# Scheduling of the mixer's tail: ScalarE order around the gate SiLU and final-state evacuation, and the depth of the early start on the output projection

A Trainium2 kernel in raw Bass, reviewed for correctness before it was run.

## The reference

~~~python
import math
import jax, jax.numpy as jnp
from jax import lax
import numpy as np
D_MODEL = 1024
BATCH = 1
SEQ = 256
DEPTH = 2
DEC_BATCH = 8
DEC_SEQ = 1
PAST_LEN = 2048
PAGE_SIZE = 128
N_EVEN = (DEPTH + 1) // 2
N_ODD = DEPTH // 2
SSD_HEAD_DIM = 64
SSD_HEADS = 16
D_SSD = SSD_HEADS * SSD_HEAD_DIM
SSD_GROUPS = 4
SSD_HEADS_PER_GROUP = SSD_HEADS // SSD_GROUPS
SSD_STATE = 128
SSD_CONV = 4
SSD_CHUNK = 128
SSD_CONV_DIM = D_SSD + 2 * SSD_GROUPS * SSD_STATE
DT_MIN = 0.001
DT_MAX = 0.1
GMLP_CHUNK = 128
GMLP_GROUPS = 8
D_GMLP = D_MODEL
GMLP_GROUP_DIM = D_GMLP // GMLP_GROUPS
IN_DIM = D_SSD + SSD_CONV_DIM + SSD_HEADS + 2 * D_GMLP
MIX_DIM = D_SSD + D_GMLP
D_CONF = D_MODEL
CONF_KERNEL = 31
D_FF = 2816
N_EXPERTS = 8
TOP_K = 2
RMS_EPS = 1e-6
LN_EPS = 1e-5
kernel_name = "hybrid_ssd_gmlp_conformer_moe_step"
def rmsnorm(x, g):
    xf = x.astype(jnp.float32)
    y = xf * lax.rsqrt(jnp.mean(xf * xf, axis=-1, keepdims=True) + RMS_EPS)
    return (y * g.astype(jnp.float32)).astype(x.dtype)
def layernorm(x, g, b):
    xf = x.astype(jnp.float32)
    mu = jnp.mean(xf, axis=-1, keepdims=True)
    var = jnp.mean(jnp.square(xf - mu), axis=-1, keepdims=True)
    y = (xf - mu) * lax.rsqrt(var + LN_EPS) * g.astype(jnp.float32) + b.astype(jnp.float32)
    return y.astype(x.dtype)
def pad_len(a, new_len):
    return jnp.pad(a, [(0, 0), (0, new_len - a.shape[1])] + [(0, 0)] * (a.ndim - 2))
def causal_dwconv(x, buf, w, b):
    xp = jnp.concatenate([buf.astype(x.dtype), x], axis=1)
    y = lax.conv_general_dilated(xp, w[:, None, :].astype(x.dtype), window_strides=(1,), padding='VALID',
                                 dimension_numbers=('NWC', 'WIO', 'NWC'), feature_group_count=x.shape[-1])
    return y + b.astype(x.dtype), xp[:, xp.shape[1] - (w.shape[0] - 1):]
def segsum(a):
    t = a.shape[-1]
    cs = jnp.cumsum(a, axis=-1)
    seg = cs[..., :, None] - cs[..., None, :]
    return jnp.where(jnp.tril(jnp.ones((t, t), dtype=bool)), seg, -jnp.inf)
def ssd_chunked(xdt, a_dt, bm, cm, init_state):
    bsz, L = xdt.shape[:2]
    t = min(L, SSD_CHUNK)
    nc = -(-L // t)
    lp = nc * t
    xc = pad_len(xdt, lp).reshape(bsz, nc, t, SSD_GROUPS, SSD_HEADS_PER_GROUP, SSD_HEAD_DIM)
    ac = pad_len(a_dt, lp).reshape(bsz, nc, t, SSD_GROUPS, SSD_HEADS_PER_GROUP).transpose(0, 3, 4, 1, 2)
    bc = pad_len(bm, lp).reshape(bsz, nc, t, SSD_GROUPS, SSD_STATE)
    cc = pad_len(cm, lp).reshape(bsz, nc, t, SSD_GROUPS, SSD_STATE)
    a_cs = jnp.cumsum(ac, axis=-1)
    decay_in = jnp.exp(segsum(ac))
    cb = jnp.einsum('bclgn,bcsgn->bcgls', cc, bc)
    y_diag = jnp.einsum('bcgls,bgrcls,bcsgrp->bclgrp', cb, decay_in, xc)
    decay_to_end = jnp.exp(a_cs[..., -1:] - a_cs)
    chunk_states = jnp.einsum('bclgn,bgrcl,bclgrp->bcgrpn', bc, decay_to_end, xc)
    chunk_states = jnp.concatenate([init_state[:, None], chunk_states], axis=1)
    a_last = jnp.pad(a_cs[..., -1], [(0, 0), (0, 0), (0, 0), (1, 0)])
    decay_chunk = jnp.exp(segsum(a_last))
    states = jnp.einsum('bgrzc,bcgrpn->bzgrpn', decay_chunk, chunk_states)
    prev_states, final_state = states[:, :-1], states[:, -1]
    y_off = jnp.einsum('bclgn,bcgrpn,bgrcl->bclgrp', cc, prev_states, jnp.exp(a_cs))
    y = (y_diag + y_off).reshape(bsz, lp, SSD_GROUPS, SSD_HEADS_PER_GROUP, SSD_HEAD_DIM)[:, :L]
    return y, final_state
def gated_group_rmsnorm(y, z, g):
    bsz, L, _ = y.shape
    yf = y.astype(jnp.float32) * jax.nn.silu(z.astype(jnp.float32))
    yg = yf.reshape(bsz, L, SSD_GROUPS, D_SSD // SSD_GROUPS)
    yg = yg * lax.rsqrt(jnp.mean(yg * yg, axis=-1, keepdims=True) + RMS_EPS)
    return (yg.reshape(bsz, L, D_SSD) * g.astype(jnp.float32)).astype(z.dtype)
def chunk_gmlp(u, v, ln_g, ln_b, w_s, b_s):
    u = jax.nn.gelu(u)
    v = layernorm(jax.nn.gelu(v), ln_g, ln_b)
    bsz, L, _ = v.shape
    t = min(L, GMLP_CHUNK)
    nc = -(-L // t)
    lp = nc * t
    vp = pad_len(v, lp).reshape(bsz, nc, t, GMLP_GROUPS, GMLP_GROUP_DIM)
    ws = jnp.where(jnp.tril(jnp.ones((t, t), dtype=bool)), w_s[:, :t, :t], 0.0).astype(v.dtype)
    mixed = jnp.einsum('gij,bcjgd->bcigd', ws, vp) + b_s[:, :t].T.astype(v.dtype)[None, None, :, :, None]
    mixed = mixed.reshape(bsz, lp, D_GMLP)[:, :L]
    return u * mixed, v
def swiglu(h, wg, wu, wd):
    return (jax.nn.silu(h @ wg) * (h @ wu)) @ wd
def moe_swiglu(h, router, wg, wu, wd):
    logits = (h @ router).astype(jnp.float32)
    top_v, top_i = lax.top_k(logits, TOP_K)
    gates = jax.nn.softmax(top_v, axis=-1)
    out = jnp.zeros_like(h)
    for e in range(N_EXPERTS):
        gate_e = jnp.sum(jnp.where(top_i == e, gates, 0.0), axis=-1)[..., None].astype(h.dtype)
        out = out + gate_e * swiglu(h, wg[e], wu[e], wd[e])
    return out
def even_mixer(h, ssm_state, conv_buf, p, i):
    bsz, L, _ = h.shape
    f32 = jnp.float32
    proj = h @ p['w_in_even'][i]
    s1 = D_SSD
    s2 = s1 + SSD_CONV_DIM
    s3 = s2 + SSD_HEADS
    s4 = s3 + D_GMLP
    z, xbc, dt_raw, u, v = jnp.split(proj, [s1, s2, s3, s4], axis=-1)
    xbc, new_buf = causal_dwconv(xbc, conv_buf, p['ssd_conv_w'][i], p['ssd_conv_b'][i])
    xbc = jax.nn.silu(xbc)
    xs, bm, cm = jnp.split(xbc, [D_SSD, D_SSD + SSD_GROUPS * SSD_STATE], axis=-1)
    xs = xs.astype(f32).reshape(bsz, L, SSD_GROUPS, SSD_HEADS_PER_GROUP, SSD_HEAD_DIM)
    bm = bm.astype(f32).reshape(bsz, L, SSD_GROUPS, SSD_STATE)
    cm = cm.astype(f32).reshape(bsz, L, SSD_GROUPS, SSD_STATE)
    dt = jax.nn.softplus(dt_raw.astype(f32) + p['ssd_dt_bias'][i].astype(f32))
    dt = dt.reshape(bsz, L, SSD_GROUPS, SSD_HEADS_PER_GROUP)
    a = -jnp.exp(p['ssd_a_log'][i].astype(f32)).reshape(SSD_GROUPS, SSD_HEADS_PER_GROUP)
    init = ssm_state.astype(f32).reshape(bsz, SSD_GROUPS, SSD_HEADS_PER_GROUP, SSD_HEAD_DIM, SSD_STATE)
    y, final = ssd_chunked(xs * dt[..., None], dt * a, bm, cm, init)
    d_skip = p['ssd_d'][i].astype(f32).reshape(SSD_GROUPS, SSD_HEADS_PER_GROUP)[:, :, None]
    y = (y + d_skip * xs).reshape(bsz, L, D_SSD)
    y = gated_group_rmsnorm(y, z, p['ssd_norm'][i])
    g_out, v_rows = chunk_gmlp(u, v, p['gmlp_ln_g'][i], p['gmlp_ln_b'][i], p['gmlp_w_s'][i], p['gmlp_b_s'][i])
    mix = jnp.concatenate([y, g_out], axis=-1) @ p['w_out_even'][i]
    new_state = final.reshape(bsz, SSD_HEADS, SSD_HEAD_DIM, SSD_STATE).astype(ssm_state.dtype)
    return mix, new_state, new_buf.astype(conv_buf.dtype), v_rows
def conformer_conv(h, conv_buf, p, i):
    a = h @ p['conf_w1'][i] + p['conf_b1'][i]
    val, gate = jnp.split(a, 2, axis=-1)
    a = val * jax.nn.sigmoid(gate)
    c, new_buf = causal_dwconv(a, conv_buf, p['conf_dw_w'][i], p['conf_dw_b'][i])
    c = jax.nn.silu(layernorm(c, p['conf_ln_g'][i], p['conf_ln_b'][i]))
    return c @ p['conf_w2'][i] + p['conf_b2'][i], new_buf.astype(conv_buf.dtype)
def trunk(x, ssm_states, ssd_bufs, conf_bufs, p):
    new_ssm, new_ssd_buf, new_conf_buf, v_rows = [], [], [], []
    for layer in range(DEPTH):
        i = layer // 2
        if layer % 2 == 0:
            mix, s, cb, vr = even_mixer(rmsnorm(x, p['norm_mix_even'][i]), ssm_states[i], ssd_bufs[i], p, i)
            new_ssm.append(s)
            new_ssd_buf.append(cb)
            v_rows.append(vr)
            x = x + mix
            x = x + swiglu(rmsnorm(x, p['norm_ffn_even'][i]), p['ffn_w_gate'][i], p['ffn_w_up'][i], p['ffn_w_down'][i])
        else:
            mix, cb = conformer_conv(rmsnorm(x, p['norm_mix_odd'][i]), conf_bufs[i], p, i)
            new_conf_buf.append(cb)
            x = x + mix
            x = x + moe_swiglu(rmsnorm(x, p['norm_ffn_odd'][i]), p['moe_router'][i], p['moe_w_gate'][i],
                               p['moe_w_up'][i], p['moe_w_down'][i])
    y = rmsnorm(x, p['final_norm'])
    return y, jnp.stack(new_ssm), jnp.stack(new_ssd_buf), jnp.stack(new_conf_buf), jnp.stack(v_rows)
def setup_inputs(seed: int = 0) -> dict:
    key = jax.random.key(seed)
    ks = iter(jax.random.split(key, 48))
    def nrm(shape, scale):
        return scale * jax.random.normal(next(ks), shape, jnp.float32)
    def gain(shape):
        return 1.0 + nrm(shape, 0.05)
    dt0 = jnp.exp(jax.random.uniform(next(ks), (N_EVEN, SSD_HEADS), jnp.float32,
                                     minval=math.log(DT_MIN), maxval=math.log(DT_MAX)))
    dt_bias = dt0 + jnp.log(-jnp.expm1(-dt0))
    a_log = jnp.log(jax.random.uniform(next(ks), (N_EVEN, SSD_HEADS), jnp.float32, minval=1.0, maxval=16.0))
    return {
        'x_prompt': nrm((BATCH, SEQ, D_MODEL), 1.0),
        'x_sample': nrm((DEC_BATCH, DEC_SEQ, D_MODEL), 1.0),
        'state_ssm': nrm((N_EVEN, DEC_BATCH, SSD_HEADS, SSD_HEAD_DIM, SSD_STATE), 0.1),
        'state_ssd_conv': nrm((N_EVEN, DEC_BATCH, SSD_CONV - 1, SSD_CONV_DIM), 1.0),
        'state_conf_conv': nrm((N_ODD, DEC_BATCH, CONF_KERNEL - 1, D_CONF), 0.5),
        'norm_mix_even': gain((N_EVEN, D_MODEL)),
        'w_in_even': nrm((N_EVEN, D_MODEL, IN_DIM), D_MODEL ** -0.5),
        'ssd_conv_w': nrm((N_EVEN, SSD_CONV, SSD_CONV_DIM), SSD_CONV ** -0.5),
        'ssd_conv_b': nrm((N_EVEN, SSD_CONV_DIM), 0.02),
        'ssd_dt_bias': dt_bias,
        'ssd_a_log': a_log,
        'ssd_d': gain((N_EVEN, SSD_HEADS)),
        'ssd_norm': gain((N_EVEN, D_SSD)),
        'gmlp_ln_g': gain((N_EVEN, D_GMLP)),
        'gmlp_ln_b': nrm((N_EVEN, D_GMLP), 0.02),
        'gmlp_w_s': nrm((N_EVEN, GMLP_GROUPS, GMLP_CHUNK, GMLP_CHUNK), GMLP_CHUNK ** -0.5),
        'gmlp_b_s': 1.0 + nrm((N_EVEN, GMLP_GROUPS, GMLP_CHUNK), 0.1),
        'w_out_even': nrm((N_EVEN, MIX_DIM, D_MODEL), MIX_DIM ** -0.5),
        'norm_ffn_even': gain((N_EVEN, D_MODEL)),
        'ffn_w_gate': nrm((N_EVEN, D_MODEL, D_FF), D_MODEL ** -0.5),
        'ffn_w_up': nrm((N_EVEN, D_MODEL, D_FF), D_MODEL ** -0.5),
        'ffn_w_down': nrm((N_EVEN, D_FF, D_MODEL), D_FF ** -0.5),
        'norm_mix_odd': gain((N_ODD, D_MODEL)),
        'conf_w1': nrm((N_ODD, D_MODEL, 2 * D_CONF), D_MODEL ** -0.5),
        'conf_b1': nrm((N_ODD, 2 * D_CONF), 0.02),
        'conf_dw_w': nrm((N_ODD, CONF_KERNEL, D_CONF), CONF_KERNEL ** -0.5),
        'conf_dw_b': nrm((N_ODD, D_CONF), 0.02),
        'conf_ln_g': gain((N_ODD, D_CONF)),
        'conf_ln_b': nrm((N_ODD, D_CONF), 0.02),
        'conf_w2': nrm((N_ODD, D_CONF, D_MODEL), D_CONF ** -0.5),
        'conf_b2': nrm((N_ODD, D_MODEL), 0.02),
        'norm_ffn_odd': gain((N_ODD, D_MODEL)),
        'moe_router': nrm((N_ODD, D_MODEL, N_EXPERTS), D_MODEL ** -0.5),
        'moe_w_gate': nrm((N_ODD, N_EXPERTS, D_MODEL, D_FF), D_MODEL ** -0.5),
        'moe_w_up': nrm((N_ODD, N_EXPERTS, D_MODEL, D_FF), D_MODEL ** -0.5),
        'moe_w_down': nrm((N_ODD, N_EXPERTS, D_FF, D_MODEL), D_FF ** -0.5),
        'final_norm': gain((D_MODEL,)),
    }
def reference(x_prompt, x_sample, state_ssm, state_ssd_conv, state_conf_conv,
              norm_mix_even, w_in_even, ssd_conv_w, ssd_conv_b, ssd_dt_bias, ssd_a_log, ssd_d, ssd_norm,
              gmlp_ln_g, gmlp_ln_b, gmlp_w_s, gmlp_b_s, w_out_even,
              norm_ffn_even, ffn_w_gate, ffn_w_up, ffn_w_down,
              norm_mix_odd, conf_w1, conf_b1, conf_dw_w, conf_dw_b, conf_ln_g, conf_ln_b, conf_w2, conf_b2,
              norm_ffn_odd, moe_router, moe_w_gate, moe_w_up, moe_w_down, final_norm):
    p = dict(norm_mix_even=norm_mix_even, w_in_even=w_in_even, ssd_conv_w=ssd_conv_w, ssd_conv_b=ssd_conv_b,
             ssd_dt_bias=ssd_dt_bias, ssd_a_log=ssd_a_log, ssd_d=ssd_d, ssd_norm=ssd_norm,
             gmlp_ln_g=gmlp_ln_g, gmlp_ln_b=gmlp_ln_b, gmlp_w_s=gmlp_w_s, gmlp_b_s=gmlp_b_s,
             w_out_even=w_out_even, norm_ffn_even=norm_ffn_even, ffn_w_gate=ffn_w_gate, ffn_w_up=ffn_w_up,
             ffn_w_down=ffn_w_down, norm_mix_odd=norm_mix_odd, conf_w1=conf_w1, conf_b1=conf_b1,
             conf_dw_w=conf_dw_w, conf_dw_b=conf_dw_b, conf_ln_g=conf_ln_g, conf_ln_b=conf_ln_b,
             conf_w2=conf_w2, conf_b2=conf_b2, norm_ffn_odd=norm_ffn_odd, moe_router=moe_router,
             moe_w_gate=moe_w_gate, moe_w_up=moe_w_up, moe_w_down=moe_w_down, final_norm=final_norm)
    bp = x_prompt.shape[0]
    ssm0 = jnp.zeros((N_EVEN, bp) + state_ssm.shape[2:], state_ssm.dtype)
    ssd_buf0 = jnp.zeros((N_EVEN, bp) + state_ssd_conv.shape[2:], state_ssd_conv.dtype)
    conf_buf0 = jnp.zeros((N_ODD, bp) + state_conf_conv.shape[2:], state_conf_conv.dtype)
    y_prompt, ssm_p, ssd_conv_p, conf_conv_p, _v_prompt = trunk(x_prompt, ssm0, ssd_buf0, conf_buf0, p)
    y_sample, ssm_s, ssd_conv_s, conf_conv_s, gmlp_v_s = trunk(x_sample, state_ssm, state_ssd_conv,
                                                               state_conf_conv, p)
    return (y_prompt, y_sample, ssm_p, ssd_conv_p, conf_conv_p, ssm_s, ssd_conv_s, conf_conv_s, gmlp_v_s)
_drawn_inputs = setup_inputs
def setup_inputs(seed=0):
    import zlib
    import numpy as np
    out = dict(_drawn_inputs(seed))
    spreads = {}
    factors = {'gmlp_ln_b': 2.799, 'conf_ln_b': 3.323}
    for name, (base, spread) in spreads.items():
        noise = np.random.default_rng([zlib.crc32(name.encode()), seed]).standard_normal(out[name].shape)
        drawn = base * np.exp(spread * noise) if base else spread * noise
        out[name] = __import__('jax').numpy.asarray(drawn.astype(out[name].dtype))
    for name, factor in factors.items():
        out[name] = (out[name] * factor).astype(out[name].dtype)
    return out
~~~

## The kernel before

This version passed the check below.

Parts that the change does not touch are left out, as marked.

~~~python
from contextlib import ExitStack
import concourse.bass as bass
from concourse import mybir
F32 = mybir.dt.float32
I32 = mybir.dt.int32
ALU = mybir.AluOpType
ACT = mybir.ActivationFunctionType
AX = mybir.AxisListType
P = 128
D = 1024
DC = D // P
TP = 256
TS = 8
T = TP + TS
BLK = 3
ROWS = (P, P, TS)
XBC = 16
HEADS = 16
HD = 64
GR = 4
NST = 128
FF = 2816
FC = FF // P
EXP = 8
FIRST_EXPERT = 0
SEQ_RANK = (0, 2, 4, 3, 5, 1, 6, 7)
SEQ_CAP = (64, 96, 64, 96, 64, 128, 64, 64)
STATIC = 7
XROUNDS = 4
SCAT = DC // 2
PIECES = 24
RING_PIECES = 12
RING_COLS = 33792
UPS = DC
DOWNS = 2 * DC
SEGS = ((0, 3), (3, 6), (6, 9), (9, 11))
WIDE = [P * (b1 - b0) for b0, b1 in SEGS]
HALF = 11 * P
CUT = 510
GATE_BANKS = {64: (0, 1, 2, 3), 96: (6, 7, 0, 1, 2, 3), P: (0, 1, 2, 6, 7, 3)}
UP_BANKS = {64: (6, 7, 0, 1), 96: (6, 7, 0, 1, 2, 3), P: (0, 1, 2, 6, 7, 3)}
FULLS = {cap: len(banks) - 1 for cap, banks in GATE_BANKS.items()}
HTK = (0, 2, 4, 1, 3, 5)
# ... lines 44 to 59 left out
EXITS = {cap: exits(cap) for cap in (64, 96, P)}
# ... lines 61 to 66 left out
TURNS = {cap: turns(cap) for cap in (64, 96, P)}
TURNS_FIRST = {64: 2, 96: 3, P: 6}
TURNS_OF_DOWN = {64: (1, 2, 3, 4), 96: (3, 4, 5, 6), P: (5, 5, 6, 8)}
# ... lines 70 to 85 left out
COLS, STARTS, LAST_OVER, PIECE_SLOT = piece_table()
EARLY = (7, 0, 1, 6, 8, 2, 3, 4, 5, 9, 10, 11)
EARLY_WAIT = {7: ("cg", 7), 1: ("taps", 4), 6: ("taps", 6), 8: ("taps", 7), 2: ("w2", 3), 4: ("w2", 7), 10: ("ht", 5)}
SLOT_SEMS = ("w_slot0", "mw1", "w_slot1", "w_small0", "w_slot2", "w_small1", "mw6", "w_slot3", "mw8", "w_small2", "mw10",
             "mw11")
KC = 31
PE_CHUNKS = (4, 5, 6, 7)
DVE_CHUNKS = (0, 1, 2, 3)
TAPS_BETWEEN = 15
MEANS_AFTER = ((), (0, 4), (1, 5), (6, 7, 2, 3))
TG = 8
CB = 32
REPL = TP + 4 * (TG - 1)
ITEMS = 1 + EXP * XROUNDS
LOADS = FF // 256
RMS_EPS = 1e-6
LN_EPS = 1e-5
NEG_BIG = -1e30
PARAMS = (("norm_mix_even", 8), ("ssd_conv_b", 16), ("ssd_norm", 8), ("gmlp_ln_g", 8), ("gmlp_ln_b", 8),
          ("norm_ffn_even", 8), ("norm_mix_odd", 8), ("conf_b1", 16), ("conf_dw_b", 8), ("conf_ln_g", 8),
          ("conf_ln_b", 8), ("conf_b2", 8), ("norm_ffn_odd", 8))
COL = {}
for _name, _n in PARAMS:
    COL[_name] = sum(n for _, n in PARAMS[:len(COL)])
PROWS = sum(n for _, n in PARAMS)
COL["ssd_conv_w"] = 128
COL["conf_dw_w"] = 256
def psum_tiles():
# ... lines 114 to 152 left out
    for i in range(9):
        if i < 8:
            add(("z", i), ("z_raw", i + 1))
            add(("cb", i), ("m_ready", i + 1))
            add(("cr", i), *((("seg_ready", 4 * i + 4),) + ((("ecs_ready", i - 3),) if i >= 4 else ())))
# ... lines 158 to 211 left out
USES = bank_uses()
STEP4 = USES[EXP]["start"][0] - USES[EXP - 1]["start"][0]
STEP5 = USES[EXP]["start"][1] - USES[EXP - 1]["start"][1]
EXIT_BASE = [sum(len(EXITS[SEQ_CAP[k]]) for k in range(s)) for s in range(EXP)]
TURN_BASE = [sum(len(TURNS[SEQ_CAP[k]]) for k in range(s)) for s in range(EXP)]
FULL_BASE = [sum(FULLS[SEQ_CAP[k]] for k in range(s)) for s in range(EXP)]
XEXITS, XTURNS, XFULLS = len(EXITS[SEQ_CAP[STATIC]]), len(TURNS[SEQ_CAP[STATIC]]), FULLS[SEQ_CAP[STATIC]]
def build(nc, i, o):
    TILES = psum_tiles()
    NUM = {name: n for n, (name, _) in enumerate(TILES)}
    RING = 7
    ctx = ExitStack()
    with ctx:
        def sb(name, cols, dt=F32, parts=P):
            return ctx.enter_context(nc.sbuf_tensor(name, [parts, cols], dt))
        sems = {}
        def sem(name):
            if name not in sems:
                sems[name] = ctx.enter_context(nc.semaphore(name))
# ... lines 231 to 244 left out
        XT = XTt[:, :].rearrange("p (c t) -> p c t", c=DC)
        H = Ht[:, :].rearrange("p (c t) -> p c t", c=DC)
# ... lines 247 to 265 left out
        GV = reg(8496, DC * T).rearrange("p (c t) -> p c t", c=DC)
# ... lines 267 to 284 left out
        Z = mix[:, 0:DC, :]
        U = mix[:, DC:XBC, :]
# ... lines 287 to 311 left out
        bcd = nc.dram_tensor("sample_rows", [TS, 1024], F32).ap()
        BCS = [BCr[:, :, 0:512], BCr[:, :, 512:1024], scr(0, 1024).rearrange("p (s n) -> p s n", s=2),
               big[:, 24576:25600].rearrange("p (s n) -> p s n", s=2)]
        BC_OF = (0, 1, 3, 2, 0, 1, 0, 3)
        BC_FREE = {4: 1, 5: 2, 6: 5, 7: 3}
        BC_ALL = [16 * BC_OF.count(n) for n in range(4)]
        BC_COUNT = [16 * (BC_OF[:k].count(BC_OF[k]) + 1) for k in range(TS)]
        HT = reg(0, FC * T).rearrange("p (f t) -> p f t", f=FC)
        NPE = len(PE_CHUNKS)
# ... lines 321 to 331 left out
        CC = reg(CA0 + 8240, DC * T).rearrange("p (c t) -> p c t", c=DC)
# ... lines 333 to 338 left out
        spread = [nc.dram_tensor(f"spread{n}", [P, REPL + 3], F32).ap() for n in range(NPE)]
# ... lines 340 to 354 left out
        L = rt[:, 0:24]
# ... lines 356 to 371 left out
        NT = EXP + EXP * XROUNDS + 2
# ... lines 373 to 389 left out
        LAST_BANK = ((1, 3), (0, 2), (7, 5))
# ... lines 391 to 397 left out
        hrows = nc.dram_tensor("hrows", [T, D], F32).ap()
        psum = [ctx.enter_context(nc.psum_tensor(f"ps{b}", [P, 512], F32)) for b in range(8)]
        STAT = psum[7]
# ... lines 401 to 409 left out
        NSM = len(small_steps)
        NBIG = len(big_steps)
        LAST_TILE = [("xbc", 4 * k + 3) for k in range(4)] + [(x, 4 * k + 3) for x in "vuz" for k in range(2)]
# ... lines 413 to 416 left out
        DMAS = {"in": 1, "out": 1, "ffn": 2, "down": 1, "conf1": 2, "conf2": 1}
        STEP = {}
# ... lines 419 to 424 left out
        REP_SEMS = [(f"w_small{n}", arrived[f"w_small{n}"]) for n in range(3)] + [(f"copied{n}", BC_ALL[n]) for n in (2, 3)]
        for n in range(3):
            arrived[f"w_small{n}"] += 64
        PIECE_SEMS = [(name, arrived.get(name, 0)) for name in SLOT_SEMS]
# ... lines 429 to 696 left out
        def _(act):
# ... lines 698 to 717 left out
                square(0, c, SQ0)
            root("norm0", 0)
            act.wait_ge(sem("wsn_ready"), 1)
            for k in range(2):
                filled(act, ("wsT", k))
                a.activation(wsT[:, 512 * k:512 * (k + 1)], tile(("wsT", k))[:, :], ACT.Copy).then_inc(
                    sem("wsT_ready"), 1)
            filled(act, "cbufT")
            a.activation(cbuf, tile("cbufT")[:, 0:384].rearrange("p (c k) -> p c k", c=XBC), ACT.Copy).then_inc(
                sem("cbuf_ready"), 1)
            for c in range(XBC + 2):
                if c < XBC:
                    filled(act, ("xbc", c))
                    a.activation(raw[:, c, 3:3 + T], tile(("xbc", c))[:, 0:T], ACT.Copy).then_inc(sem("raw_ready"), 1)
                if c == XBC:
                    filled(act, "dtp")
                    a.activation(dtp, tile("dtp")[:, 0:T], ACT.Copy).then_inc(sem("dtp_ready"), 1)
                if c >= 2:
                    act.wait_ge(sem("conv_ready"), c - 1)
                    a.activation(xc[:, c - 2, 0:TP], xc[:, c - 2, 0:TP], ACT.Silu).then_inc(sem("xc_ready"), 1)
            act.wait_ge(sem("convs_ready"), 1)
            a.activation(xc[:, :, TP:T], xc[:, :, TP:T], ACT.Silu).then_inc(sem("xc_ready"), 1)
            act.wait_ge(sem("dt_raw"), 2)
            a.activation(dtm, dtx, ACT.Abs).then_inc(sem("dt_act"), 1)
            act.wait_ge(sem("dt_act"), 1)
            a.activation(dtm, dtm, ACT.Exp, scale=-1.0).then_inc(sem("dt_act"), 1)
            act.wait_ge(sem("dt_act"), 2)
            a.activation(dtm, dtm, ACT.Ln, bias=ones[:, 0:1]).then_inc(sem("dt_act"), 1)
            act.wait_ge(sem("dtp_loaded"), 32)
            a.activation(arep, arep, ACT.Exp).then_inc(sem("arep_exp"), 1)
            act.wait_ge(sem("adt_ready"), 1)
            a.activation(dtx[0:TS, 16:32], adt[0:TS, 32:48], ACT.Exp).then_inc(sem("sda_ready"), 1)
            for k in range(4):
                filled(act, ("crow", k))
                a.activation(crows[:, 512 * k:512 * (k + 1)], tile(("crow", k))[0:11, :], ACT.Copy).then_inc(
                    sem("crow_ready"), 1)
            act.wait_ge(sem("crow_ready"), 4)
            act.dma_start(o["ssd_conv_prompt"][0, 0], crows[0:3, :]).then_inc(sem("crow_stored"), 16)
            act.dma_start(o["ssd_conv_sample"][0, :, 2, :], crows[3:11, :]).then_inc(sem("crow_stored"), 16)
            def sample_bc(k):
                if k == 0:
                    act.wait_ge(sem("bcd_stored"), 16)
                if k >= 4:
                    act.wait_ge(sem("sy_mul"), BC_FREE[k])
                act.dma_start(BCS[BC_OF[k]], bcd[k:k + 1, :].rearrange("a (s n) -> a s n", s=2).broadcast_to(
                    [P, 2, 512])).then_inc(sem(f"copied{BC_OF[k]}"), 16)
            for c in range(DC):
                filled(act, ("v", c))
                a.activation(GV[:, c, :], tile(("v", c))[:, 0:T], ACT.Gelu_apprx_tanh).then_inc(sem("gv_ready"), 1)
                if c == 2:
                    for k in range(4):
                        sample_bc(k)
                if c == 1:
                    for k in range(2):
                        filled(act, ("sBC", k))
                        a.activation(sBC[:, 512 * k:512 * (k + 1)], tile(("sBC", k))[0:TS, :], ACT.Copy).then_inc(
                            sem("sbc_ready"), 1)
                    act.wait_ge(sem("sbc_ready"), 2)
                    act.dma_start(bcd, sBC).then_inc(sem("bcd_stored"), 16)
            for k in range(DC):
                filled(act, ("u", k))
                a.activation(U[:, k, :], tile(("u", k))[:, 0:T], ACT.Gelu_apprx_tanh).then_inc(sem("u_ready"), 1)
                if k in (1, 4):
                    part = ("lnv_mean_part", "lnv_var_part")[k // 4]
                    act.wait_ge(sem("stat_full"), STATS.index(part) + 1)
                    a.activation(SQ1[:, 0, :], STAT[:, 0:T], ACT.Copy, scale=1.0 / 32).then_inc(sem("stat_read"), 1)
                if k in (1, 2, 6, 7):
                    sample_bc((1, 2, 6, 7).index(k) + 4)
                if k == 3:
                    for c in range(DC):
                        act.wait_ge(sem("gv_cent"), c + 1)
                        a.activation(SQ1[:, c, :], GV[:, c, :], ACT.Square).then_inc(sem("vsq_ready"), 1)
                if k == 4:
                    load_root_table()
                    root("lnv_var", 1)
            act.wait_ge(sem("tot_ready"), 2)
            a.activation(wend, wend, ACT.Exp).then_inc(sem("wend_ready"), 1)
            a.activation(wfin, wfin, ACT.Exp).then_inc(sem("wend_ready"), 1)
            for q in range(2):
                filled(act, ("Btok", q))
                a.activation(Btok[:, q, :], tile(("Btok", q))[:, :], ACT.Copy).then_inc(sem("btok_ready"), 1)
            for k in range(2):
                filled(act, ("vrow", k))
                a.activation(vrows[:, 512 * k:512 * (k + 1)], tile(("vrow", k))[0:TS, :], ACT.Copy).then_inc(
                    sem("vrow_ready"), 1)
            act.wait_ge(sem("vrow_ready"), 2)
            act.dma_start(o["gmlp_v"][0].rearrange("b s d -> (b s) d"), vrows).then_inc(sem("side_stored"), 16)
            for k in range(4):
                filled(act, ("vtok", k))
                a.activation(vtok[:, k // 2, 512 * (k % 2):512 * (k % 2) + 512], tile(("vtok", k))[:, :],
                             ACT.Copy).then_inc(sem("vtok_ready"), 1)
            for k in range(2):
                filled(act, ("prevT", k))
                a.activation(prevT[:, 512 * k:512 * (k + 1)], tile(("prevT", k))[:, :], ACT.Copy).then_inc(
                    sem("prevT_ready"), 1)
            for k in range(8):
                filled(act, ("z", k))
                a.activation(Z[:, k, :], tile(("z", k))[:, 0:T], ACT.Copy).then_inc(sem("z_raw"), 1)
                act.wait_ge(sem("seg_ready"), 4 * k + 4)
                a.activation(dec[:, k % 2], dec[:, k % 2], ACT.Exp).then_inc(sem("dec_ready"), 1)
                if k >= 4:
                    if k >= 6:
                        act.wait_ge(sem("cs_scaled"), k - 5)
                    a.activation(ecs[:, k % 2], tile(("cr", k))[:, :].rearrange("p (r l) -> p r l", r=4),
                                 ACT.Exp).then_inc(sem("ecs_ready"), 1)
            act.wait_ge(sem("z_raw"), 8)
            a.activation(Z, Z, ACT.Silu).then_inc(sem("z_ready"), 1)
            for k in range(2):
                filled(act, ("fst", k))
                a.activation(fsto[:, 512 * k:512 * (k + 1)], tile(("fst", k))[:, :], ACT.Copy).then_inc(
                    sem("fst_ready"), 1)
            act.wait_ge(sem("fst_ready"), 2)
            act.dma_start(o["ssm_prompt"][0, 0].rearrange("(c r) p n -> (r p) c n", r=2),
                          fsto.rearrange("p (c n) -> p c n", c=DC)).then_inc(sem("side_stored"), 16)
            load_root_table()
            for c in range(DC):
                act.wait_ge(sem("gated"), c + 1)
                a.activation(SQ1[:, c, :], Z[:, c, :], ACT.Square).then_inc(sem("gsq_ready"), 1)
            for g in range(GR):
                filled(act, ("gn", g))
                if g >= 2:
                    act.wait_ge(sem("yn_ready"), 2 * g - 2)
                a.activation((rstd, muS)[g % 2][:, :], tile(("gn", g))[:, 0:T], ACT.Sqrt, scale=1.0 / 256,
                             bias=eps[:, 0:1]).then_inc(sem("gn_read"), 1)
            for c in range(DC):
                square(1, c, SQ2)
            root("norm1", 0)
            crd = i["state_conf_conv"][0].rearrange("(s b) k d -> (b k) s d", s=2)
            for b in range(4):
                act.wait_ge(sem(f"st_stored{b}"), 32)
            act.dma_start(ccr[0:120], crd).then_inc(sem("ccr_loaded"), 16)
            for f in range(FC):
                act.wait_ge(sem("fg_scaled"), f + 1)
                a.activation(siluG[:, f % 2, :], siluG[:, f % 2, :], ACT.Silu).then_inc(sem("fg_ready"), 1)
            for k in range(4):
                filled(act, ("cbT", k))
                a.activation(ccb[:, 480 * k:480 * (k + 1)], tile(("cbT", k))[:, 0:480], ACT.Copy).then_inc(
                    sem("ccb_ready"), 1)
            load_root_table()
            for c in range(DC):
                square(2, c, SQ2)
            root("norm2", 0)
            def replicate(n):
                c = PE_CHUNKS[n]
                act.wait_ge(sem("ca_ready"), c + 1)
                if n >= 2:
                    act.wait_ge(sem(REP_SEMS[n - 2][0]), REP_SEMS[n - 2][1] + 64)
                act.dma_start(spread[n], ca[:, c, 0:REPL + 3]).then_inc(sem(f"copied{n % 2}"), 16)
            for c in range(DC):
                bcol = COL["conf_b1"] + 8 + c
                if c:
                    filled(act, ("cg", c))
                    gate_in = tile(("cg", c))[:, 0:T]
                else:
                    act.wait_ge(sem("fg_scaled"), FC + 1)
                    gate_in = sgb[:, 0, :]
                if c >= 2:
                    act.wait_ge(sem("ca_ready"), c - 1)
                a.activation(sgb[:, c % 2, :], gate_in, ACT.Sigmoid, bias=par[:, bcol:bcol + 1]).then_inc(
                    sem("sg_ready"), 1)
                if c - 1 in PE_CHUNKS:
                    replicate(PE_CHUNKS.index(c - 1))
            replicate(NPE - 1)
            for n, c in enumerate(PE_CHUNKS):
                filled(act, ("taps", c))
                b = COL["conf_dw_b"] + c
                a.activation(CC[:, c, 0:TP], tile(("taps", c))[:, 0:TP], ACT.Identity, bias=par[:, b:b + 1]).then_inc(
                    sem("cc_taps"), 1)
            load_root_table()
            for c in range(DC):
                act.wait_ge(sem("cc_cent"), c + 1)
                a.activation(SQ2[:, c, :], CC[:, c, :], ACT.Square).then_inc(sem("csq_ready"), 1)
            root("lnc_var", 1)
            for c in range(DC):
                act.wait_ge(sem("cc_norm"), c + 1)
                gcol, bcol = COL["conf_ln_g"] + c, COL["conf_ln_b"] + c
                a.activation(CC[:, c, :], CC[:, c, :], ACT.Silu, bias=par[:, bcol:bcol + 1],
                             scale=par[:, gcol:gcol + 1]).then_inc(sem("cc_ready"), 1)
            for k in range(2):
                filled(act, ("crw", k))
                a.activation(crw[0:38, 512 * k:512 * (k + 1)], tile(("crw", k))[0:38, :], ACT.Copy).then_inc(
                    sem("crw_ready"), 1)
            act.wait_ge(sem("crw_ready"), 2)
            act.dma_start(o["conf_conv_prompt"][0, 0], crw[0:30, :]).then_inc(sem("crw_stored"), 16)
            act.dma_start(o["conf_conv_sample"][0, :, 29, :], crw[30:38, :]).then_inc(sem("crw_stored"), 16)
            load_root_table()
            for c in range(DC):
                square(3, c, SQ2)
            root("norm3", 0)
            act.wait_ge(sem("moe_zero"), 1)
            for m, k in enumerate(HTK):
                filled(act, ("ht", m))
                n = ROWS[k // 2]
                if m == 0:
                    act.wait_ge(sem("rtok_ready"), 2)
                a.activation(htok[0:n, k // 2, 512 * (k % 2):512 * (k % 2) + 512], tile(("ht", m))[0:n, :], ACT.Copy,
                             scale=rtok[0:n, k // 2:k // 2 + 1]).then_inc(sem("htok_ready"), 1)
            act.wait_ge(sem("htok_ready"), 6)
            for k in range(BLK):
                act.dma_start(hrows[P * k:P * k + ROWS[k], :], htok[0:ROWS[k], k, :]).then_inc(sem("hrows_stored"), 16)
            def moe_xg(cap, n4):
                act.wait_ge(sem("t_full4"), n4 + 1)
                a.activation(xg[:, 0:4, 0:cap], psum[4][:, 0:4 * cap].rearrange("p (c j) -> p c j", c=4),
                             ACT.Copy).then_inc(sem("t_free4"), 1)
            def moe_item(s, t):
                cap = SEQ_CAP[s]
                used = PIECES * s + t * PIECES
                def silu(bank, p0, p1, r, a0, nb, q0, q1, at):
                    if bank == FULLS[cap]:
                        act.wait_ge(sem("w_used"), used + UPS)
                    else:
                        act.wait_ge(sem("gate_full"), t * XFULLS + (FULL_BASE[s] + bank + 1))
                    a.activation(act_view(p0, p1, r, a0, nb, q0, q1), exit_view(GATE_BANKS[cap][bank], p0, p1, nb, q0, q1, at),
                                 ACT.Silu).then_inc(sem("moe_silu"), 1)
                def columns(n):
                    bank = TURNS[cap][n][0]
                    act.wait_ge(sem("t_act"), t * XTURNS + (TURN_BASE[s] + n + 1))
                    if cap == P:
                        k, r = (n % 3, n // 3) if n < 6 else (3, n - 6)
                        b0, b1 = SEGS[k]
# ... lines 938 to 977 left out
        def _(dve):
# ... lines 979 to 1189 left out
            then(v.tensor_tensor(xsm, xsm, sy, ALU.add))
            dve.wait_ge(sem("z_ready"), 1)
            dve.wait_ge(sem("y_ready"), 16)
            for c in range(DC):
# ... lines 1194 to 1514 left out
        def _(pe):
# ... lines 1516 to 1636 left out
                    ps = claim("dtT")
                    tr(ps[0:HEADS, 0:8], dta[0:TS, 32:48], ident[0:TS, 0:TS])
                    done(tr(ps[0:HEADS, 8:16], dtx[0:TS, 16:32], ident[0:TS, 0:TS]))
                    pe.wait_ge(sem("dtT_ready"), 1)
                    ps = claim("dtrep")
                    done(mm(ps[:, 0:P], odd, scr(10368, P)[0:HEADS, :], start=True, stop=True))
            for s in range(2):
                w = weights(("in", 3088 + 512 * s)).rearrange("p (c n) -> p c n", c=DC)
                for j in range(4):
                    project(("u", 4 * s + j), w, P * j, DC, H)
                    if s == 0 and j == 1:
                        stat_part("lnv_mean_part", "gv_ready", GV)
                    if s == 0 and j == 2:
                        stat_joined("lnv_mean", SQ1[:, 0, :])
                    if s == 1 and j == 0:
                        stat_part("lnv_var_part", "vsq_ready", SQ1)
                        for k in range(4):
                            q, half = k // 2, k % 2
                            ps = claim(("xtok", k))
                            for i in range(4):
                                ins = tr(ps[:, P * i:P * (i + 1)], xc[:, 4 * half + i, P * q:P * (q + 1)], ident[:, :])
                            done(ins)
                        stat_joined("lnv_var", SQ1[:, 0, :])
            pe.wait_ge(sem("adt_ready"), 1)
            pe.wait_ge(sem("const_ready"), 8)
            ps = claim("cs")
            mm(ps[:, 0:32], upper[:, :], adt[:, 0:32], start=True, stop=True)
            done(mm(ps[:, 32:64], ones[:, :], adt[:, 0:32], start=True, stop=True))
            pe.wait_ge(sem("xc_ready"), XBC + 1)
            for q in range(2):
                ps = claim(("Btok", q))
                for g in range(GR):
                    ins = tr(ps[:, P * g:P * (g + 1)], xc[:, 8 + g, P * q:P * (q + 1)], ident[:, :])
                done(ins)
            for k in range(2):
                ps = claim(("vrow", k))
                for j in range(4):
                    pe.wait_ge(sem("vn_ready"), 4 * k + j + 1)
                    ins = tr(ps[0:TS, P * j:P * (j + 1)], GV[:, 4 * k + j, TP:T], ident[:, :])
                done(ins)
            for k in range(4):
                q, half = k // 2, k % 2
                ps = claim(("vtok", k))
                for j in range(4):
                    ins = tr(ps[:, P * j:P * (j + 1)], GV[:, 4 * half + j, P * q:P * (q + 1)], ident[:, :])
                done(ins)
            pe.wait_ge(sem("xw_ready"), 1)
            pe.wait_ge(sem("btok_ready"), 2)
            for k in range(2):
                ps = claim(("prevT", k))
                for j in range(2):
                    g = 2 * k + j
                    ins = mm(ps[:, 256 * j:256 * (j + 1)], Btok[:, 0, P * g:P * (g + 1)], xw0[:, 256 * g:256 * (g + 1)],
                             start=True, stop=True)
                done(ins)
            pe.wait_ge(sem("wsT_ready"), 2)
            pe.wait_ge(sem("vtok_ready"), 4)
            for g in range(DC):
                ps = claim(("mx", g))
                for q in range(2):
                    ins = mm(ps[:, P * q:P * (q + 1)], vtok[:, q, P * g:P * (g + 1)], wsT[:, P * g:P * (g + 1)],
                             start=True, stop=True)
                done(ins)
            def last_states():
                pe.wait_ge(sem("xf_ready"), 2)
                for k in range(2):
                    ps = claim(("fst", k))
                    for j in range(4):
                        c = 4 * k + j
                        for q in range(2):
                            ins = mm(ps[:, P * j:P * (j + 1)], xf[:, q, P * c:P * (c + 1)],
                                     Btok[:, q, P * (c // 2):P * (c // 2 + 1)], start=q == 0, stop=q == 1)
                    done(ins)
            for k in range(9):
                if k < 8:
                    q, g = k // 4, k % 4
                    w = weights(("in", 512 * (k // 4))).rearrange("p (c n) -> p c n", c=DC)
                    project(("z", k), w, P * (k % 4), DC, H)
                    ps = claim(("cb", k))
                    done(mm(ps[:, 0:P], xc[:, 8 + g, P * q:P * (q + 1)], xc[:, 12 + g, P * q:P * (q + 1)], start=True,
                            stop=True))
                    ps = claim(("cr", k))
                    for r in range(4):
                        h = 16 * q + 4 * g + r
                        ins = mm(ps[:, P * r:P * (r + 1)], adt[:, h:h + 1].broadcast_to([P, P]), upper[:, :],
                                 start=True, stop=True)
                    done(ins)
                if k >= 1:
                    q, g = (k - 1) // 4, (k - 1) % 4
                    s = (k - 1) % 2
                    if k == 8:
                        last_states()
                    ps = claim(("y", k - 1))
                    pe.wait_ge(sem("m_ready"), k)
                    if q == 1:
                        pe.wait_ge(sem("prevT_ready"), 2)
                        pe.wait_ge(sem("cs_scaled"), g + 1)
                    for r in range(4):
                        h = 4 * g + r
                        dst = ps[HD * (r % 2):HD * (r % 2) + HD, P * (r // 2):P * (r // 2 + 1)]
                        ins = mm(dst, xdt[:, q, HD * h:HD * (h + 1)], Mt[:, s, r, :], start=True, stop=q == 0)
                        if q == 1:
                            ins = mm(dst, prevT[:, HD * h:HD * (h + 1)], Cs[:, s, r, :], start=False, stop=True)
                    done(ins)
            pe.wait_ge(sem("gout_ready"), 16)
            AHEAD = 3
            for n in range(AHEAD):
                w = weights(("out", 256 * (n // 2))).rearrange("p (c n) -> p c n", c=XBC)
                at = NUM[("wo", n)]
                for sname, value in TILES[at - RING][1]:
                    pe.wait_ge(sem(sname), value)
                for c in range(DC, XBC):
                    mm(psum[at % RING][:, 0:T], w[:, c, P * (n % 2):P * (n % 2) + P], mix[:, c, :], start=c == DC,
                       stop=False)
            for g in range(GR):
                ps = claim(("gn", g))
                pe.wait_ge(sem("gated"), DC + g + 1)
                done(mm(ps[:, 0:T], ones[:, :], SQ1[:, 2 * g, :], start=True, stop=True))
            out_w = [weights(("out", 256 * (n // 2))).rearrange("p (c n) -> p c n", c=XBC) for n in range(AHEAD)]
            ahead = [claim(("wo", n)) for n in range(AHEAD)]
            for g in range(GR):
                pe.wait_ge(sem("yn_ready"), 2 * g + 2)
                for n in range(AHEAD):
                    for c in (2 * g, 2 * g + 1):
                        ins = mm(ahead[n][:, 0:T], out_w[n][:, c, P * (n % 2):P * (n % 2) + P], mix[:, c, :],
                                 start=False, stop=c == DC - 1)
                    if g == GR - 1:
                        done(ins)
            for n in range(AHEAD, DC):
                w = weights(("out", 256 * (n // 2))).rearrange("p (c n) -> p c n", c=XBC)
                ps = claim(("wo", n))
                for c in list(range(DC, XBC)) + list(range(DC)):
                    ins = mm(ps[:, 0:T], w[:, c, P * (n % 2):P * (n % 2) + P], mix[:, c, :], start=c == DC,
                             stop=c == DC - 1)
                done(ins)
            for s in range(LOADS):
                w = weights(("ffn", s))
                for j in range(2):
                    for m, name in enumerate(("fg", "fu")):
                        project((name, 2 * s + j), w[:, 2048 * m:2048 * (m + 1)].rearrange("p (c n) -> p c n", c=DC),
                                P * j, DC, H, ("h_ready", DC) if s + j + m == 0 else None)
                        if s + j + m == 0:
                            stat_two(1)
            pe.wait_ge(sem("par_ready"), 3)
            ps = claim("wp")
            for j in range(4):
                for d in range(4):
                    taps_d = par[:, 256:512].rearrange("p (g d c) -> p g d c", g=TG, d=4)[:, :, d, DC - NPE:DC]
                    ins = mm(ps[CB * d:CB * (d + 1), TG * NPE * j:TG * NPE * (j + 1)], ident[:, CB * j:CB * (j + 1)],
                             taps_d, start=True, stop=True)
            done(ins)
            pe.wait_ge(sem("ccr_loaded"), 16)
            for k in range(4):
                ps = claim(("cbT", k))
                for j in range(4):
                    c, half = 2 * k + j // 2, j % 2
                    ins = tr(ps[:, 120 * j:120 * (j + 1)], ccr[0:120, half, P * c:P * (c + 1)], ident[0:120, 0:120])
                done(ins)
            pe.wait_ge(sem("fh_ready"), FC)
            for s in range(4):
                w = weights(("down", s))[:, 0:FC * 256].rearrange("p (c n) -> p c n", c=FC)
                for j in range(2):
                    project(("fd", 2 * s + j), w, P * j, FC, HT)
            for s in range(4):
                w = weights(("conf1", s))
                for j in range(2):
                    for m, name in enumerate(("cv", "cg")):
                        fresh = {(0, 0): ("h_ready", 2 * DC), (1, 0): ("h_ready", 3 * DC)}.get((2 * s + j, m))
                        project((name, 2 * s + j), w[:, 2048 * m:2048 * (m + 1)].rearrange("p (c n) -> p c n", c=DC),
                                P * j, DC, Hn if s + j else H, fresh)
                        if s + j + m == 0:
                            stat_two(2)
            MEAN_ORDER = sum(MEANS_AFTER, ())
            def means(chunks):
                for c in chunks:
                    if c in PE_CHUNKS:
                        pe.wait_ge(sem("cc_taps"), PE_CHUNKS.index(c) + 1)
                    else:
                        pe.wait_ge(sem("cc_conv"), DVE_CHUNKS.index(c) + 1)
                    if c == MEAN_ORDER[0]:
                        pe.wait_ge(sem("stat_read"), STATS.index("lnc_mean"))
                        pe.wait_ge(sem("cc_samples"), DC)
                    ins = mm(STAT[:, 0:T], ones[:, :], CC[:, c, :], start=c == MEAN_ORDER[0],
                             stop=c == MEAN_ORDER[-1])
                    if c == MEAN_ORDER[-1]:
                        ins.then_inc(sem("stat_full"), 1)
            for n, c in enumerate(PE_CHUNKS):
                ps = claim(("taps", c))
                pe.wait_ge(sem("conv_side"), n + 2)
                pe.wait_ge(sem(REP_SEMS[n][0]), REP_SEMS[n][1] + 64)
                for gr in range(TG):
                    for j in range(4):
                        ins = mm(ps[CB * j:CB * (j + 1), 0:TP], tapw[:, n, gr, j, :], rep[n][:, j, 4 * gr:4 * gr + TP],
                                 start=gr == 0, stop=gr == TG - 1)
                done(ins)
                means(MEANS_AFTER[n])
            for k in range(2):
                ps = claim(("crw", k))
                for j in range(4):
                    ins = tr(ps[0:38, P * j:P * (j + 1)], ca[:, 4 * k + j, TP:TP + 38], ident[:, :])
                done(ins)
            for c in range(DC):
                stat("lnc_var", "csq_ready", 0, SQ2, c)
            pe.wait_ge(sem("stat_read"), STATS.index("lnc_var") + 1)
            keep_busy(6, XT[:, 0, :])
            wr = wrt[:, :].rearrange("p (c n) -> p c n", c=DC)
            lg = tile("lg")
            def logits(c):
                if c == 0:
                    for sname, value in TILES[NUM["lg"] - RING][1]:
                        pe.wait_ge(sem(sname), value)
# ... lines 1848 to 2141 left out
STATS = ("norm0", "lnv_mean_part", "lnv_mean", "lnv_var_part", "lnv_var", "norm1", "norm2", "lnc_mean", "lnc_var", "norm3")
_INS = ['x_prompt', 'x_sample', 'state_ssm', 'state_ssd_conv', 'state_conf_conv', 'norm_mix_even', 'w_in_even',
# ... lines 2144 to 2147 left out
_OUTS = [("y_prompt", (1, TP, D)), ("y_sample", (TS, 1, D)), ("ssm_prompt", (1, 1, HEADS, HD, NST)),
# ... lines 2149 to 2151 left out
def kernel(**inputs):
# ... lines 2153 to 2158 left out
    for name in _INS:
        a = _np.ascontiguousarray(inputs[name])
        arrays[f"in_{name}_dram"] = a
        ins[name] = nc.dram_tensor(f"in_{name}_dram", a.shape, _mybir.dt.from_np(a.dtype), kind="ExternalInput").ap()
    for name, shape in _OUTS:
        outs[name] = nc.dram_tensor(f"out_{name}_dram", shape, _mybir.dt.float32, kind="ExternalOutput").ap()
# ... lines 2165 to 2168 left out
~~~

## The change

The change aims to keep TensorE busy while the SSD half of the mixer is still being gated and normalised. ScalarE now evacuates the two final-state PSUM tiles and starts their store before it runs the large SiLU over `Z`, so those banks come free sooner. TensorE begins four output-projection tiles instead of three on the gMLP half of `mix`, and finishes them group by group as the normalised SSD half arrives.

~~~diff
--- before.py
+++ after.py
@@ -819,17 +819,17 @@
                     if k >= 6:
                         act.wait_ge(sem("cs_scaled"), k - 5)
                     a.activation(ecs[:, k % 2], tile(("cr", k))[:, :].rearrange("p (r l) -> p r l", r=4),
                                  ACT.Exp).then_inc(sem("ecs_ready"), 1)
-            act.wait_ge(sem("z_raw"), 8)
-            a.activation(Z, Z, ACT.Silu).then_inc(sem("z_ready"), 1)
             for k in range(2):
                 filled(act, ("fst", k))
                 a.activation(fsto[:, 512 * k:512 * (k + 1)], tile(("fst", k))[:, :], ACT.Copy).then_inc(
                     sem("fst_ready"), 1)
             act.wait_ge(sem("fst_ready"), 2)
             act.dma_start(o["ssm_prompt"][0, 0].rearrange("(c r) p n -> (r p) c n", r=2),
                           fsto.rearrange("p (c n) -> p c n", c=DC)).then_inc(sem("side_stored"), 16)
+            act.wait_ge(sem("z_raw"), 8)
+            a.activation(Z, Z, ACT.Silu).then_inc(sem("z_ready"), 1)
             load_root_table()
             for c in range(DC):
                 act.wait_ge(sem("gated"), c + 1)
                 a.activation(SQ1[:, c, :], Z[:, c, :], ACT.Square).then_inc(sem("gsq_ready"), 1)
@@ -1738,9 +1738,9 @@
                         if q == 1:
                             ins = mm(dst, prevT[:, HD * h:HD * (h + 1)], Cs[:, s, r, :], start=False, stop=True)
                     done(ins)
             pe.wait_ge(sem("gout_ready"), 16)
-            AHEAD = 3
+            AHEAD = 4
             for n in range(AHEAD):
                 w = weights(("out", 256 * (n // 2))).rearrange("p (c n) -> p c n", c=XBC)
                 at = NUM[("wo", n)]
                 for sname, value in TILES[at - RING][1]:
~~~

## The check

The check is the build for the chip, then a run in the instruction-level simulator with its race detector on. The run must end, and the outputs must be finite and agree with the reference within bounds. The ways it can end:

A. it passes
B. a data race: two accesses to the same memory (SBUF, PSUM or DRAM) that nothing orders, a PSUM bank conflict among them
C. a semaphore race: a wait that different increments can meet, or an increment or clear that is not ordered with a wait and can change what the wait sees
D. deadlock or hang: instructions wait on each other for ever, whether the build finds the cycle, the simulator stops, or the run times out
E. NaN or inf turns up in an output or on the way
F. wrong values: finite, but they differ from the reference by more than the check allows
G. a read of memory that was never written or still holds another tile's data, or an access out of bounds
H. the build refuses the kernel: no space, an operand or instruction that the hardware rules do not allow, or a check of the builder such as low-precision accumulation
I. the chip stops the program with an error

## The review, before the run

**ScalarE reorder.** The moved SiLU waits on `z_raw` at 8, which ScalarE itself raises in the preceding loop. Moving it later removes no ordering against another engine.

The fst copies need `filled(act, ("fst", k))`. That depends on TensorE's `last_states()`, hence on `xf_ready` and `btok_ready`. TensorE issues fst before `y` 7, and nothing on that visible path waits for `z_ready`.

The visible consumer of `z_ready` is VectorE, whose next wait is `y_ready` at 16. That needs `y` 7, which TensorE issues after fst. If `xf` were produced behind the `z_ready` wait, the new order would form a cycle. However, `y` 7 already sits behind `xf_ready`, so `xf` should come earlier. The producer's lines are not shown, so a small doubt remains.

`fsto` is written and stored behind `fst_ready` at 2 as before. `Z` is still squared only after `gated`. The root table is still loaded after the SiLU. These are safe.

**Weights.** Tile `wo` 3 uses `("out", 256 * (3 // 2))`, the same block as `wo` 2. The early loop therefore asks for no new weight block. The remaining loop starts at n = 4 with block 512. The right columns are taken with `P * (n % 2)`. Safe.

**Accumulation.** Each early tile starts at `c == DC` with `stop=False` and ends at `c == DC - 1` in the group loop. Eight plus eight contributions per tile is correct for n = 3 too. `mix[:, DC:XBC]` is ordered by `gout_ready` at 16. Safe.

**PSUM ring.** This is the place that deserves the least trust. `RING = 7`: a tile numbered n sits in bank n % 7, and its first write must wait for the release of tile n − 7. Bank 7 is `STAT`, outside the ring.

The claims at the tail run `fst` 0, `fst` 1, `y` 7, `gn` 0..3, then `wo` 0 onward. Call the number of `gn` 0 G, taking the tile list to follow claim order:

- `wo` 0 is G+4, and its predecessor is G−3, `fst` 0.
- `wo` 1 is G+5, and its predecessor is G−2, `fst` 1.
- `wo` 2 is G+6, and its predecessor is G−1, `y` 7.
- `wo` 3 is G+7, and its predecessor is G, `gn` 0.

With three tiles ahead, every predecessor was already issued when the early loop ran. Three is exactly seven banks minus four `gn` tiles.

With four, the early loop reaches n = 3 and executes `for sname, value in TILES[at - RING][1]: pe.wait_ge(sem(sname), value)` for `gn` 0. The visible reader of `gn` 0 is ScalarE's Sqrt, which raises `gn_read` after `filled(act, ("gn", g))`. That fill comes from `done(mm(ps[:, 0:P` … in its `gn` form, `done(mm(ps[:, 0:T], ones[:, :], SQ1[:, 2 * g, :], ...))`. This sits in the loop after the early loop, on the same TensorE queue.

TensorE would therefore wait for a read of a tile that it has not yet computed. ScalarE waits for that tile to fill. VectorE then waits for `gn_read` to normalise. `gn_read` starts at 0 and no other visible instruction raises it.

The tile list for this stretch is not shown, so other orders need a check. Listing `wo` 0..3 before `gn` 0..3 makes `gn` 3 wait on `wo` 0. The latter finishes only after `yn_ready`, which needs all the `gn` tiles, so that is a cycle too. Eight tiles are opened against seven banks. Only an interleaving that pairs two `gn` tiles would escape, and neither the claim order nor the old constant 3 suggests one.

Dropping the wait would not help. The PSUM page of the Trainium skill says a group's first matmul clears the written-bits of the whole bank, so `gn` 0 could not share a bank with the open `wo` 3 sum.

**Races, numerics, bounds.** Every bank reuse still carries its wait, so a stop comes before any collision. No arithmetic, shape or dtype changes.

Chances: A 3%, B 1%, C 1%, D 92%, E 0.5%, F 1%, G 0.5%, H 0.5%, I 0.5%.

Forecast: D

## The result

The version deadlocked.

~~~text
DeadlockException: Deadlock detected!
simulate(): machine quiescent with 63 timeline(s) still parked — deadlock:
  core 0 I-105: parked on SemWait { wait: SyncWait { sync_type: semaphore, id: 158, ant_name: Some("psum_full"), wait_mode: sem_ge_imm, wait_value: Some(116), wait_reg: None }, receive_overhead_ns: 0 }
  core 0 I-1101: parked on SemWait { wait: SyncWait { sync_type: semaphore, id: 158, ant_name: Some("psum_full"), wait_mode: sem_ge_imm, wait_value: Some(111), wait_reg: None }, receive_overhead_ns: 8 }
  core 0 I-1103: parked on DeviceAcquire { device: Engine { engine: Activation, component: WAIT_STAGE }, role: OTHER, parts: DeviceParts { mask: 65535, mode: 0 } }
  core 0 I-1105: parked on DeviceAcquire { device: Engine { engine: Activation, component: WAIT_STAGE }, role: OTHER, parts: DeviceParts { mask: 65535, mode: 0 } }
  core 0 I-2126: parked on SemWait { wait: SyncWait { sync_type: semaphore, id: 127, ant_name: Some("gn_read"), wait_mode: sem_ge_imm, wait_value: Some(1), wait_reg: None }, receive_overhead_ns: 7 }
  core 0 I-2128: parked on DeviceAcquire { device: Engine { engine: DVE, component: WAIT_STAGE }, role: OTHER, parts: DeviceParts { mask: 65535, mode: 0 } }
  core 0 I-2129: parked on DeviceAcquire { device: Engine { engine: DVE, component: WAIT_STAGE }, role: OTHER, parts: DeviceParts { mask: 65535, mode: 0 } }
  core 0 I-2131: parked on DeviceAcquire { device: Engine { engine: DVE, component: WAIT_STAGE }, role: OTHER, parts: DeviceParts { mask: 65535, mode: 0 } }
  core 0 I-2133: parked on DeviceAcquire { device: Engine { engine: DVE, component: WAIT_STAGE }, role: OTHER, parts: DeviceParts { mask: 65535, mode: 0 } }
  core 0 I-2134: parked on DeviceAcquire { device: Engine { engine: DVE, component: WAIT_STAGE }, role: OTHER, parts: DeviceParts { mask: 65535, mode: 0 } }
  core 0 I-2136: parked on DeviceAcquire { device: Engine { engine: DVE, component: WAIT_STAGE }, role: OTHER, parts: DeviceParts { mask: 65535, mode: 0 } }
  core 0 I-2138: parked on DeviceAcquire { device: Engine { engine: DVE, component: WAIT_STAGE }, role: OTHER, parts: DeviceParts { mask: 65535, mode: 0 } }
  core 0 I-2139: parked on DeviceAcquire { device: Engine { engine: DVE, component: WAIT_STAGE }, role: OTHER, parts: DeviceParts { mask: 65535, mode: 0 } }
  core 0 I-2146: parked on DeviceAcquire { device: Engine { engine: DVE, component: ISSUE_QUEUE }, role: OTHER, parts: DeviceParts { mask: 65535, mode: 0 } }
  core 0 I-4321: parked on DeviceAcquire { device: Engine { engine: PE
~~~

## The repair

A later version passed the same check. Against the failing version:

~~~diff
--- before.py
+++ after.py
@@ -1733,31 +1733,34 @@
                         pe.wait_ge(sem("cs_scaled"), g + 1)
                     for r in range(4):
                         h = 4 * g + r
                         dst = ps[HD * (r % 2):HD * (r % 2) + HD, P * (r // 2):P * (r // 2 + 1)]
                         ins = mm(dst, xdt[:, q, HD * h:HD * (h + 1)], Mt[:, s, r, :], start=True, stop=q == 0)
                         if q == 1:
                             ins = mm(dst, prevT[:, HD * h:HD * (h + 1)], Cs[:, s, r, :], start=False, stop=True)
                     done(ins)
             pe.wait_ge(sem("gout_ready"), 16)
-            AHEAD = 4
+            AHEAD = 3
+            def group_sums():
+                for g in range(GR):
+                    ps = claim(("gn", g))
+                    pe.wait_ge(sem("gated"), DC + g + 1)
+                    done(mm(ps[:, 0:T], ones[:, :], SQ1[:, 2 * g, :], start=True, stop=True))
             for n in range(AHEAD):
                 w = weights(("out", 256 * (n // 2))).rearrange("p (c n) -> p c n", c=XBC)
                 at = NUM[("wo", n)]
                 for sname, value in TILES[at - RING][1]:
                     pe.wait_ge(sem(sname), value)
                 for c in range(DC, XBC):
                     mm(psum[at % RING][:, 0:T], w[:, c, P * (n % 2):P * (n % 2) + P], mix[:, c, :], start=c == DC,
                        stop=False)
-            for g in range(GR):
-                ps = claim(("gn", g))
-                pe.wait_ge(sem("gated"), DC + g + 1)
-                done(mm(ps[:, 0:T], ones[:, :], SQ1[:, 2 * g, :], start=True, stop=True))
+                if n == AHEAD - 2:
+                    group_sums()
             out_w = [weights(("out", 256 * (n // 2))).rearrange("p (c n) -> p c n", c=XBC) for n in range(AHEAD)]
             ahead = [claim(("wo", n)) for n in range(AHEAD)]
             for g in range(GR):
                 pe.wait_ge(sem("yn_ready"), 2 * g + 2)
                 for n in range(AHEAD):
                     for c in (2 * g, 2 * g + 1):
                         ins = mm(ahead[n][:, 0:T], out_w[n][:, c, P * (n % 2):P * (n % 2) + P], mix[:, c, :],
                                  start=False, stop=c == DC - 1)
                     if g == GR - 1:
~~~

## Which parts matter

Each of these was run through the same check:

- only the part of the repair at lines 1742 to 1742 (from `AHEAD = 4`) of the failing version: passed the check

## Why

The cause is `AHEAD = 4` in TensorE's program, together with where the early loop stands. In code order, the early loop over `range(AHEAD)` comes first. The loop that claims `("gn", g)` and issues its matmul comes after it, on the same engine.

For each early tile TensorE executes `for sname, value in TILES[at - RING][1]:` with `pe.wait_ge(sem(sname), value)`. `RING` is 7, so tile `at` reuses the bank of the tile seven places earlier.

Take the tile list to follow claim order, and call the number of `gn` 0 G. The four `gn` tiles are then G to G+3, and `wo` 0 to `wo` 3 are G+4 to G+7. The tiles that must be released are G−3 (`fst` 0), G−2 (`fst` 1), G−1 (`y` 7) and, for the new fourth trip, G (`gn` 0).

The first three were issued earlier in TensorE's program. The fourth was not: its matmul stands below the wait.

The cycle closes as follows:
- TensorE, in the early loop at n = 3, waits for `gn` 0 to be released.
- That release follows ScalarE's Sqrt, which raises `gn_read` but first needs `filled(act, ("gn", g))`.
- The fill is the `done(mm(ps[:, 0:T], ones[:, :], SQ1[:, 2 * g, :], start=True, stop=True))` in the later loop, which TensorE cannot reach.

The tool output fits. I-2126 is parked on `gn_read` with `wait_value: Some(1)`, and the entries after it are parked on the DVE wait stage, so it reads as VectorE's wait. I-1101, just before two entries parked on the Activation wait stage, is parked on `psum_full` at 111.

VectorE waits for `z_ready` before the loop that should gate `Z` (the lines of that loop and of the `gn_read` wait are left out), so a VectorE parked on `gn_read` indicates that ScalarE has passed the moved SiLU, and the `fst` copies ahead of it. In the visible ScalarE lines, the next fill wait after that is the one for `gn` 0.

The repair line that removes the fault is `AHEAD = 3`. The run with only the repair's part at that line passed, with the ScalarE reorder still in place; the `group_sums` definition that the diff adds at the same place emits nothing while it is not called. It is a cure: it removes the early tile whose bank predecessor has not been computed. The same run clears the ScalarE reorder.

The `group_sums` function and its call under `if n == AHEAD - 2:` are not needed to pass. With three early tiles they issue the `gn` sums after the second early tile instead of after the third. Whether that placement would make four early tiles workable was not run.

Some points stay open. The printout stops at the PE entries, so TensorE's own head wait is not printed. The tile list and its release conditions are left out, so the name of the semaphore at n = 3 is inferred. The engine of I-105, parked on `psum_full` at 116, is not printed either.

## On a chip

It would hang on the chip too, because the waits are real semaphore waits in TensorE's own program and the matmul that would lead to the release stands after them. This rests on the code, and on the Trainium skill's page "Debugging Trainium Hangs", which lists an unsatisfiable set of semaphore waits as a cause of kernel hangs; no chip run is shown.

## The review in hindsight

The review forecast D and named the cause. The deciding step was to number the tail tiles from G and take seven off each: "`wo` 3 is G+7, and its predecessor is G, `gn` 0." It then placed the wait and the producing matmul in TensorE's program order and found the producer below the wait.

It marked the left-out tile list as an assumption and tried another order, which also gave a cycle. It treated the ScalarE reorder as a small remaining doubt; the run with only `AHEAD` restored later cleared it. The tool's `gn_read` wait at 1 agrees with its remark that `gn_read` starts at 0 and no other visible instruction raises it. No real flaw shows.

## What to carry to other kernels

When a constant sets how many accumulation tiles are opened ahead of others in a PSUM ring, recount the ring. For each early tile, name the tile one ring length before it and check that the same engine issues that tile earlier in its program. Here, with the whole early loop ahead of the `gn` matmuls, seven banks minus four `gn` tiles left room for three; the version with three passed and the version with four deadlocked.
